# A change to a kernel

A Trainium2 kernel in Tile. Each change is traced through the code before it is run; then its result is given, and at the end why.

## The inputs

From the reference program:

~~~python
D_MODEL = 1024
BATCH = 1
SEQ = 256
DEPTH = 2
ATTN_HEADS = 16
HEAD_DIM = 64
ATTN_WIDTH = ATTN_HEADS * HEAD_DIM
IDX_HEADS = 8
IDX_DIM = 64
IDX_SCALE = (IDX_HEADS ** -0.5) * (IDX_DIM ** -0.5)
TOPK_MAX = 256
Q_BLOCK = 128
ROPE_THETA = 10000.0
D_INNER = 2 * D_MODEL
SSM_HEAD_DIM = 64
SSM_HEADS = D_INNER // SSM_HEAD_DIM
SSM_GROUPS = 4
HEADS_PER_GROUP = SSM_HEADS // SSM_GROUPS
D_STATE = 128
SSM_CONV = 4
SSM_CHUNK = 256
XBC_WIDTH = D_INNER + 2 * SSM_GROUPS * D_STATE
D_FF = 2816
FFN_CONV = 3
EPS = 1e-6
SPLITS = (ATTN_WIDTH, ATTN_WIDTH, ATTN_WIDTH, IDX_HEADS * IDX_DIM, IDX_DIM, IDX_HEADS,
          D_INNER, XBC_WIDTH, SSM_HEADS, D_MODEL, D_MODEL)
IN_WIDTH = sum(SPLITS)
SPLIT_POINTS = tuple(int(v) for v in np.cumsum(SPLITS)[:-1])
MLA_HEADS = 8
MLA_NOPE = 64
MLA_ROPE = 32
MLA_QK = MLA_NOPE + MLA_ROPE
MLA_V = 64
MLA_Q_RANK = 384
MLA_KV_RANK = 256
ROPE_BASE = 10000.0
GLA_HEADS = 4
GLA_DK = 64
GLA_DV = 128
GLA_GATE_RANK = 16
GLA_TAU = 16.0
def setup_inputs(seed=0):
    out = dict(first_inputs(seed))
    for name, value in second_inputs(seed + 1).items():
        if name != "x":
            out[name + "_2"] = value
    return out
def setup_inputs(seed=0):
    import zlib
    import numpy as np
    out = dict(_drawn_inputs(seed))
    spreads = {}
    factors = {'q_norm_g': 6.884,
     'k_norm_g': 6.712,
     'ssm_conv_b': 8.0,
     'd_skip': 3.078,
     'ffn_conv_b': 8.0,
     'norm1_g_2': 3.066,
     'mla_q_norm_g_2': 8.0,
     'mla_kv_norm_g_2': 8.0,
     'mla_q_head_g_2': 8.0,
     'mla_k_head_g_2': 8.0,
     'gla_b_gate_2': 3.114,
     'gla_out_g_2': 6.472,
     's5_lam_re_2': 64.0,
     's5_lam_im_2': 24.192,
     's5_b_re_2': 33.864,
     's5_b_im_2': 34.128,
     's5_c_re_2': 34.016,
     's5_c_im_2': 34.672,
     's5_log_dt_2': 25.488,
     's5_b_glu_2': 62.724,
     'gate_b_2': 8.0,
     'norm2_g_2': 4.225}
    for name, (base, spread) in spreads.items():
        noise = np.random.default_rng([zlib.crc32(name.encode()), seed]).standard_normal(out[name].shape)
        drawn = base * np.exp(spread * noise) if base else spread * noise
        out[name] = __import__('jax').numpy.asarray(drawn.astype(out[name].dtype))
    for name, factor in factors.items():
        out[name] = (out[name] * factor).astype(out[name].dtype)
    return out
~~~

## The kernel

This version passes the check below. Parts that the changes do not touch are left out, as marked.

~~~python
import math
from contextlib import ExitStack
import numpy as np
import concourse.bass as bass
import concourse.tile as tile
from concourse import mybir
from concourse._compat import with_exitstack
import concourse._compat as _compat
def _quiet(msg, *args, **kwargs):
    pass
_compat.warn_once_per_call_stack = _quiet
_compat.log.warn_once_per_call_stack = _quiet
F32 = mybir.dt.float32
F32R = mybir.dt.float32r
I32 = mybir.dt.int32
AF = mybir.ActivationFunctionType
OP = mybir.AluOpType
AX = mybir.AxisListType
EPS = 1e-6
RSQRT_BITS = 0x5F3759DF
T = 256
D = 1024
NEG = -3.0e38
SENT = -3.3e38
SPLIT_AT = -3.15e38
IDX_SCALE = (8 ** -0.5) * (64 ** -0.5)
TWO_PI = 2.0 * math.pi
MAGIC = 12582912.0
# ... lines 29 to 31 left out
PI_SAFE = 3.1415925
LOG1P = tuple(2.0 * x for x in (1.0, 0.33333158493, 0.20012426376, 0.13980713487, 0.14087332785))
SP = 1024
C_Q, C_K, C_V, C_IQ, C_IK, C_IW, C_Z, C_XBC, C_DT, C_GA, C_GM = (
    0, 1024, 2048, 3072, 3584, 3648, 3656, 5704, 8776, 8808, 9832)
E_CQ, E_CKV, E_KPE, E_GQ, E_GK, E_GV, E_GLR, E_GR, E_SU, E_GATE = (
    0, 384, 640, 672, 928, 1184, 1696, 1712, 2224, 2736)
def _slabs_t(name, l, col, kts, m=128):
    return [(name, l, kt * 128, col, m) for kt in kts]
ATTN_O = ((0, 0, 0, 1), (0, 1, 0, 1), (0, 1, 0, 1), (0, 0, 0, 1), (2, 0, 0, 0))
EARLY = (0, 4)
ADA_A = (range(16, 40), range(20, 40))
ADA_X = ((), ())
ADA_O = (range(40, 48), range(40, 48))
ADA_UP = range(8, 16)
ADA_O1 = range(8)
O_FREE = 32
ADA_DOWN = range(16, 20)
def weight_plan():
    plan = []
    def ada(l, cols):
        return [("ada", l, c) for c in cols]
    def mixed(slabs, extra):
        out, done = [], 0
        for i, s in enumerate(slabs):
            out.append(s)
            upto = len(extra) * (i + 1) // len(slabs)
            out += extra[done:upto]
            done = upto
        return out
# ... lines 62 to 146 left out
    out, stream, pos, col, parts = [], [], None, SP, 0
# ... lines 148 to 160 left out
def _cols(a):
    a = np.asarray(a).reshape(-1, 128)
    return np.ascontiguousarray(a.T)
def small_params(inp):
    items = []
    def add(key, a):
        items.append((key, a))
    for l in range(2):
# ... lines 169 to 179 left out
        add(("dtb", l), _cols(np.tile(np.asarray(inp["dt_bias"][l]), 4)))
        add(("alog", l), _cols(np.tile(np.asarray(inp["a_log"][l]), 4)))
# ... lines 182 to 190 left out
    at, n = {}, 0
    for key, a in items:
        at[key] = (n, a.shape[1])
        n += a.shape[1]
    return at, np.ascontiguousarray(np.concatenate([a for _, a in items], axis=1))
# ... lines 196 to 212 left out
    at, n = {}, 0
    for k, a in items.items():
        at[k] = (n, a.shape[1])
        n += a.shape[1]
    return at, np.ascontiguousarray(np.concatenate(list(items.values()), axis=1).astype(np.float32))
# ... lines 218 to 220 left out
    plan = weight_plan()
    places, stream = place(plan)
# ... lines 223 to 229 left out
    for s, at in zip(plan, places):
# ... lines 231 to 260 left out
class HL:
    def __init__(self, hi, lo, per=4):
        self.h, self.l, self.per = hi, lo, per
    def hi(self, k):
        return self.h[k // self.per][:, k % self.per, :]
    def lo(self, k):
        return self.l[k // self.per][:, k % self.per, :]
@with_exitstack
def program(ctx: ExitStack, tc: tile.TileContext, a, out, pp_at, cst_at):
    nc = tc.nc
    V, S, G, PE, SY = nc.vector, nc.scalar, nc.gpsimd, nc.tensor, nc.sync
    cpool = ctx.enter_context(tc.tile_pool(name="cpool", bufs=1))
    wpool = ctx.enter_context(tc.tile_pool(name="wpool", bufs=1))
    slots = ctx.enter_context(tc.tile_pool(name="slots", bufs=1))
    tmp = ctx.enter_context(tc.tile_pool(name="tmp", bufs=1))
    ps_mm = ctx.enter_context(tc.tile_pool(name="psmm", bufs=1, space=bass.MemoryType.PSUM))
    ps_x = ctx.enter_context(tc.tile_pool(name="psx", bufs=1, space=bass.MemoryType.PSUM))
    dram = ctx.enter_context(tc.tile_pool(name="dram", bufs=1, space=bass.MemoryType.DRAM))
    NSLOT = 21
    NFILL = 4
    PUP = 4
    PDN = 2
    LATE = 6
# ... lines 284 to 286 left out
    NTH = 2
    NSC = 2
    LAG = 2
    SHARE = {"w_ff2_2": 3, "w_ff1_2": 4, "w_ssm_o": 4, "w_out_2": 3}
    ADA_POOL = (3, 6, 9)
    CHAIN = 2
    SQ_PAIRS = (3, 3, 3, 3)
    SQ_ENG = G
    FF1_X = (4, 5)
    UP_X = (2,3)
    NORM_AT = (0, 3)
    cst = cpool.tile([128, a["cst"].shape[1]], F32, name="cst")
    pp = cpool.tile([128, a["pp"].shape[1]], F32, name="pp")
    ones = cpool.tile([128, 128], F32, name="ones")
    eps = cpool.tile([128, 1], F32, name="eps")
    hpi = cpool.tile([128, 1], F32, name="hpi")
    cact = slots.tile([128, 4, 256], F32, name="cact", tag="s4", bufs=NSLOT).rearrange("p a b -> p (a b)")
    S.dma_start(cact, bass.AP(tensor=a["c"].tensor, offset=a["c"].offset, ap=[[0, 128], [1, 1024]]))
    xns = [slots.tile([128, 4, 256], F32, name="xn", tag="s4", bufs=NSLOT) for _ in range(2)]
    xns = [x.rearrange("p a b -> p (a b)") for x in xns]
    for t in range(2):
        S.dma_start(xns[t], a["x"][t * 128:(t + 1) * 128])
    S.dma_start(cst, a["cst"])
    S.dma_start(pp, a["pp"])
    V.memset(ones, 1.0)
    V.memset(eps, EPS)
    V.memset(hpi, math.pi / 2)
    def C(key):
        o, n = cst_at[key]
        return cst[:, o:o + n]
    def P(key, j=None):
        o, n = pp_at[key]
        return pp[:, o:o + n] if j is None else pp[:, o + j:o + j + 1]
    ident = C("ident")
    def slot(dt=F32, name="s4"):
        return slots.tile([128, 4, 256], dt, name=name, tag="s4", bufs=NSLOT)
    def fill(name):
        return slots.tile([128, 4, 256], F32, name=name, tag="fill", bufs=NFILL)
    def t256(name="t256", dt=F32):
        return tmp.tile([128, 256], dt, name=name, tag="t256", bufs=N256)
    def t512(name="t512", dt=F32):
        return tmp.tile([128, 512], dt, name=name, tag="t512", bufs=N512)
    def t384(name):
        return tmp.tile([128, 384], F32, name=name, tag="t384", bufs=N384)
    def tiny(n, name="tiny"):
        return tmp.tile([128, n], F32, name=name, tag=f"tiny{n}", bufs={24: 1, 16: 4, 64: 1}.get(n, 8))
    def pmm():
        return ps_mm.tile([128, 512], F32, name="pmm", tag="pmm", bufs=4)
    def px():
        return ps_x.tile([128, 512], F32, name="px", tag="px", bufs=4)
    plan = weight_plan()
    places, stream = place(plan)
    AHEAD = 3
    NRAW = 5
    NHI = 4
    NLO = 3
    PRIO = 1500
    split = {}
    st = {"at": 0, "made": 0}
    until = {}
    wpos = [i for i, x in enumerate(stream) if x[0] == "w"]
    for k, i in enumerate(wpos):
        until[i] = wpos[k + AHEAD] if k + AHEAD < len(wpos) else len(stream) - 1
    first_use = {}
    for s, at in zip(plan, places):
        if at is not None:
            first_use.setdefault(at[0], s[0])
    def make(i):
        raw = wpool.tile([128, SP], F32, name="raw", tag="raw", bufs=NRAW)
        what = stream[i]
        with tc.high_priority(offset=PRIO):
            if what[0] == "w":
                st["load"] = SY.dma_start(raw, a["w"][what[1]]).ins
                hi = wpool.tile([128, SP], F32R, name="whi", tag="whi", bufs=NHI)
                lo = wpool.tile([128, SP], F32R, name="wlo", tag="wlo", bufs=NLO)
                S.activation(hi, raw, AF.Copy)
                name = first_use[i]
                eng = V if name in SHARE and what[1] % SHARE[name] == 0 else G
                eng.tensor_tensor(lo, raw, hi, OP.subtract)
                split[i] = (hi, lo)
            else:
                ada_part(raw, what[1], what[2])
    def need_ada(l, cols):
        for i, x in enumerate(stream):
            if x[0] == "ada" and x[1] == l and x[2] in cols:
                while st["made"] <= i:
                    make(st["made"])
                    st["made"] += 1
    def weight(n, name):
        while plan[st["at"]][0] == "ada":
            st["at"] += 1
        i = st["at"]
        assert plan[i][0] == name and plan[i][4] == n, (plan[i], name, n)
        pos, col = places[i]
        st["at"] += 1
        while st["made"] <= min(until[pos], len(stream) - 1):
            make(st["made"])
            st["made"] += 1
        hi, lo = split[pos]
        st["last"] = (pos, col, n)
        return hi[:, col:col + n], lo[:, col:col + n]
    def lin_t(name, src, kts, m=128, parts=(128,), n=T, ps=None):
        ps = pmm() if ps is None else ps
        kts = list(kts)
        for q, kt in enumerate(kts):
            if parts == (128,):
                wh, wl = weight(m, name)
            else:
                wh, wl = joined([(weight(c, name), st["last"])[1] for c in parts])
            PE.matmul(ps[:m, :n], wh, src.hi(kt), start=q == 0, stop=False)
            PE.matmul(ps[:m, :n], wh, src.lo(kt), start=False, stop=False)
            PE.matmul(ps[:m, :n], wl, src.hi(kt), start=False, stop=q == len(kts) - 1)
        return ps
    def joined(at):
        pos, col, n = at[0]
        for p, c, m in at[1:]:
            assert p == pos and c == col + n
            n += m
        hi, lo = split[pos]
        return hi[:, col:col + n], lo[:, col:col + n]
    def add_n(ps, src, kt, w, start, stop):
        n = w[0].shape[-1]
        for t in range(2):
            ts = slice(t * 128, t * 128 + 128)
            PE.matmul(ps[t][:, :n], src.hi(kt)[:, ts], w[0], start=start, stop=False)
            PE.matmul(ps[t][:, :n], src.hi(kt)[:, ts], w[1], start=False, stop=False)
            PE.matmul(ps[t][:, :n], src.lo(kt)[:, ts], w[0], start=False, stop=stop)
    def lin_n(name, src, kts, n):
        ps = [pmm(), pmm()]
        kts = list(kts)
        for q, kt in enumerate(kts):
            add_n(ps, src, kt, weight(n, name), q == 0, q == len(kts) - 1)
        return ps
    def evict(ps, dst, ss, at):
        S.activation(dst, ps, AF.Copy)
        sq = t512("sqn")
        S.activation(sq, ps, AF.Square)
        V.tensor_reduce(ss[:, at:at + 8], sq.rearrange("p (h d) -> p h d", d=64), AX.X, OP.add)
    def new_hl(n, name):
        k = (n + 3) // 4
        return HL([slot(F32R, name + "h") for _ in range(k)], [slot(F32R, name + "l") for _ in range(k)])
    def to_hl(dst, k, src, bias=None, scale=None, eng=None):
        if bias is not None:
            S.activation(dst.hi(k), src, AF.Identity, bias=bias)
            V.scalar_tensor_tensor(dst.lo(k), src, bias, dst.hi(k), OP.add, OP.subtract)
        elif scale is not None:
            S.activation(dst.hi(k), src, AF.Copy, scale=scale)
            V.scalar_tensor_tensor(dst.lo(k), src, scale, dst.hi(k), OP.mult, OP.subtract)
        else:
            S.activation(dst.hi(k), src, AF.Copy)
            (eng or V).tensor_tensor(dst.lo(k), src, dst.hi(k), OP.subtract)
    def rsqrt(v, n):
        q, r = tiny(n, "rq"), tiny(n, "rr")
        ri = r.bitcast(I32)
        V.tensor_scalar(ri, v.bitcast(I32), 1, None, OP.logical_shift_right)
        V.tensor_scalar(ri, ri, -1, RSQRT_BITS, OP.mult, OP.add)
        for _ in range(3):
            V.tensor_tensor(q, r, r, OP.mult)
            V.scalar_tensor_tensor(q, q, -0.5, v, OP.mult, OP.mult)
            V.scalar_tensor_tensor(r, q, 1.5, r, OP.add, OP.mult)
        return r
    def mean_eps(ss, n, width, eps_=EPS):
        v = tiny(n, "rv")
        V.tensor_scalar(v, ss, 1.0 / width, eps_, OP.mult, OP.add)
        return v
    def add_squares(ps, sq, first, last, col=0):
        for t in range(2):
            PE.matmul(ps[:, col + t:col + t + 1], sq[:, t * 128:(t + 1) * 128], ones[:, 0:1],
                      start=first and t == 0, stop=last, skip_group_check=True)
    def sumsq(tiles, ps=None, col=0, pairs=0):
        ps = px() if ps is None else ps
# ... lines 458 to 468 left out
    def spread(r, ps, col=0):
        for t in range(2):
            PE.matmul(ps[:, col + t * 128:col + (t + 1) * 128], r[:, t:t + 1].to_broadcast([128, 128]), ident,
                      start=True, stop=True)
        return ps[:, col:col + T]
    X = [slot(name="x"), slot(name="x")]
    def xt(j):
        return X[j // 4][:, j % 4, :]
    class Norm:
        def __init__(self, gcol=None, shift=None, late=0):
            self.ps, self.gcol = px(), gcol
            self.acc = tmp.tile([128, T], F32, name="nacc", tag="nacc", bufs=1)
            self.done, self.late, self.shift = 0, late, shift
            if shift is None:
                self.xg = None if gcol is None else new_hl(8, "xg")
            elif not late:
                self.room()
        def room(self):
            room = [[slot(dt, "xg").rearrange("p a b -> p (a b)")[:, :3 * (T + 2)].rearrange(
                "p (a b) -> p a b", a=3) for dt in (F32R, F32R)] for _ in range(3)]
            self.xg = HL([x for x, _ in room], [x for _, x in room], 3)
            for i, (x, y) in enumerate(room):
                n = min(3, 8 - 3 * i)
                s_ = self.shift[:, 3 * i:3 * i + n, None].to_broadcast([128, n, 2])
                S.activation(x[:, :n, T:], s_, AF.Copy)
                V.tensor_tensor(y[:, :n, T:], s_, x[:, :n, T:], OP.subtract)
        def add(self, j):
            sq = t256("sq") if j else self.acc
            S.activation(sq, xt(j), AF.Square)
            if 0 < j < 7:
                V.tensor_tensor(self.acc, self.acc, sq, OP.add)
            if j >= 6:
                add_squares(self.ps, self.acc if j == 6 else sq, j == 6, j == 7)
            if self.late and j == self.late:
                self.room()
            if self.gcol is not None and j >= self.late:
                for k in range(self.done, j + 1):
                    g = self.gcol[:, k:k + 1]
                    hi = self.xg.hi(k)[:, :T]
                    S.activation(hi, xt(k), AF.Identity, scale=g)
                    V.scalar_tensor_tensor(self.xg.lo(k)[:, :T], xt(k), g, hi, OP.mult, OP.subtract)
                self.done = j + 1
        def close(self):
            self.v = mean_eps(self.ps[:, :2], 2, D)
            self.r = tmp.tile([128, T], F32, name="nr", tag="nr", bufs=1)
            S.activation(self.r, spread(rsqrt(self.v, 2), px()), AF.Copy)
        def tile(self, h, j, gcol, shift=None):
            v = t256("nv")
            V.scalar_tensor_tensor(v, xt(j), gcol[:, j:j + 1], self.r, OP.mult, OP.mult)
            to_hl(h, j, v, None if shift is None else shift[:, j:j + 1])
    def reduce_angle(dst, ang, shape_like):
        n = shape_like("rn")
        V.tensor_scalar(n, ang, 1.0 / TWO_PI, MAGIC, OP.mult, OP.add)
        V.tensor_scalar(n, n, MAGIC, None, OP.subtract)
        V.scalar_tensor_tensor(dst, n, -CW1, ang, OP.mult, OP.add)
        V.scalar_tensor_tensor(dst, n, -CW2, dst, OP.mult, OP.add)
        V.scalar_tensor_tensor(dst, n, -CW3, dst, OP.mult, OP.add)
        V.tensor_scalar(dst, dst, PI_SAFE, -PI_SAFE, OP.min, OP.max)
    def sincos(sn, cs, r, scratch):
        S.activation(sn, r, AF.Sin)
        S.activation(scratch, r, AF.Abs)
        S.activation(cs, scratch, AF.Sin, bias=hpi, scale=-1.0)
    def log1pexp_neg(x, y, mk):
        e, z, z2 = mk("e"), mk("z"), mk("z2")
        S.activation(e, x, AF.Abs)
        S.activation(e, e, AF.Exp, scale=-1.0)
        V.tensor_scalar(z, e, 2.0, None, OP.add)
        V.reciprocal(z, z)
        V.tensor_tensor(z, z, e, OP.mult)
        V.tensor_tensor(z2, z, z, OP.mult)
        V.tensor_scalar(y, z2, LOG1P[4], None, OP.mult)
        for k in (3, 2, 1):
            V.scalar_tensor_tensor(y, y, LOG1P[k], z2, OP.add, OP.mult)
        V.scalar_tensor_tensor(y, y, LOG1P[0], z, OP.add, OP.mult)
    def transpose_to(dst, srcs, m, ncol):
        ps = px()
        for j, s in enumerate(srcs):
            PE.transpose(ps[:m, j * ncol:(j + 1) * ncol], s, ident[:ncol, :ncol])
        S.activation(dst, ps[:m, :len(srcs) * ncol].rearrange("p (j c) -> p j c", c=ncol), AF.Copy)
    cth = slot(name="cth").rearrange("p a b -> p (a b)")
    S.activation(cth, cact, AF.Tanh, scale=0.5)
    V.scalar_tensor_tensor(cact, cth, 1.0, cact, OP.add, OP.mult)
    mods = [cpool.tile([128, 48], F32, name=f"mod{l}") for l in range(2)]
    seg = [cpool.tile([128, 16, 4], F32, name=f"seg{l}") for l in range(2)]
# ... lines 553 to 557 left out
        at = col % 8 * 2 + col // 8
# ... lines 559 to 567 left out
    modb = [cpool.tile([128, 48], F32, name=f"modb{l}") for l in range(2)]
    gmod = [cpool.tile([128, 16], F32, name=f"gmod{l}") for l in range(2)]
    def ada_done(l, cols):
        if cols[0] < 16:
            V.tensor_reduce(mods[l][:, cols[0]:cols[-1] + 1:cols.step], seg[l][:, cols[0]:cols[-1] + 1:cols.step],
                            AX.X, OP.add)
        pick = lambda x: x[:, cols[0]:cols[-1] + 1:cols.step]
        V.tensor_tensor(pick(modb[l]), pick(mods[l]), pick(P(("b_ada", l))), OP.add)
    with tc.high_priority(offset=2 * PRIO):
        for t in range(2):
            xf = xns[t]
            for q in range(2):
                transpose_to(X[q][:, :, t * 128:(t + 1) * 128],
                             [xf[:, (q * 4 + j) * 128:(q * 4 + j + 1) * 128] for j in range(4)], 128, 128)
        norms = [Norm()]
        for j in range(8):
            norms[0].add(j)
    posi = cpool.tile([128, 2], I32, name="posi")
    S.dma_start(posi, a["pos"])
    posf = cpool.tile([128, 2], F32, name="posf")
    V.tensor_copy(posf, posi)
    rcos = cpool.tile([128, 2, 32], F32, name="rcos")
    rsin = cpool.tile([128, 2, 32], F32, name="rsin")
    ang = cpool.tile([128, 2, 32], F32, name="ang")
    for t in range(2):
        V.tensor_scalar(ang[:, t, :], C("inv"), posf[:, t:t + 1], None, OP.mult)
    angr = cpool.tile([128, 2, 32], F32, name="angr")
    reduce_angle(angr, ang, lambda n: tiny(64, n).rearrange("p (a b) -> p a b", a=2))
    sincos(rsin, rcos, angr, ang)
    def load_rows(ofs, n):
        rows = tmp.tile([128, 192], F32, name="rows", tag="rows", bufs=1)
        SY.dma_start(rows[:, :n], bass.AP(tensor=a["rows"].tensor, offset=a["rows"].offset + ofs,
                                          ap=[[0, 128], [1, n]]))
        return rows
    def gain_tables(rows, gofs, cos, sin, half, name):
        tb = tmp.tile([128, 4, 2, 32], F32, name=name, tag="gtab", bufs=2)
        g1 = rows[:, gofs:gofs + half][:, None, :].to_broadcast([128, 2, half])
        g2 = rows[:, gofs + half:gofs + 2 * half][:, None, :].to_broadcast([128, 2, half])
        for i, (c, g) in enumerate(((cos, g1), (sin, g2), (cos, g2), (sin, g1))):
            G.tensor_tensor(tb[:, i, :, :half], c, g, OP.mult)
        return tb
# ... lines 609 to 622 left out
    def attention(heads, qT, kT, scale, bias, vN, out_hl):
        for h0 in heads:
            pr = {}
            for t, hs in ((1, (h0, h0 + 2)), (1, (h0 + 1, h0 + 3)), (0, (h0, h0 + 2)), (0, (h0 + 1, h0 + 3))):
# ... lines 627 to 631 left out
                s = t512("sc") if t else tmp.tile([128, 256], F32, name="sc", tag="sc", bufs=NSC)
# ... lines 633 to 665 left out
    def scale1(l, ks):
        cs = slice(ks[0], ks[-1] + 1)
        ada_done(l, range(ks[0], 16, 8) if len(ks) == 1 else range(16))
        V.scalar_tensor_tensor(gmod[l][:, cs], modb[l][:, 8 + ks[0]:9 + ks[-1]], 1.0, P(("n1", l))[:, cs],
                               OP.add, OP.mult)
    def block1(l):
        nx = norms.pop()
        with tc.high_priority(offset=0 if l else 2 * PRIO):
# ... lines 674 to 679 left out
        for k in range(8):
# ... lines 681 to 683 left out
            elif k < EARLY[l]:
                sc, u = tiny(1, "sc"), t256("upre")
                S.activation(sc, first[k][:, T:T + 1], AF.Copy, scale=0.5)
                V.tensor_tensor(u, first[k][:, :T], nx.r, OP.mult)
                S.activation(ga[k // 4][:, k % 4, :], u, AF.Tanh, bias=sc, scale=0.5)
            nx.tile(h, k, g1, s1)
        rows = load_rows(l * 320, 128)
        wm = [joined([(weight(n, "w_in"), st["last"])[1] for n in (32, 64, 8)]) for _ in range(8)]
        ps, pn = px(), [[pmm(), pmm()] for _ in range(2)]
        for k in range(8):
            PE.matmul(ps[:104, :T], wm[k][0], h.hi(k), start=k == 0, stop=False)
            PE.matmul(ps[:104, :T], wm[k][0], h.lo(k), start=False, stop=False)
            PE.matmul(ps[:104, :T], wm[k][1], h.hi(k), start=False, stop=k == 7)
            for p_ in pn:
                add_n(p_, h, k, weight(512, "w_in"), k == 0, k == 7)
        misc = t256("misc")
        S.activation(misc[:104], ps[:104, :T], AF.Copy)
        mN = tmp.tile([128, 2, 104], F32, name="mN", tag="mN", bufs=1)
# ... lines 702 to 705 left out
        ss = {nm: tiny(32, "ss") for nm in "qk"}
# ... lines 707 to 712 left out
        dtcs = tmp.tile([64, 256], F32, name="dtcs", tag="dtcs", bufs=1)
# ... lines 714 to 728 left out
        dcN = tmp.tile([128, 2, 64], F32, name="dcN", tag="dcN", bufs=1)
        transpose_to(dcN, [dtcs[:, t * 128:(t + 1) * 128] for t in range(2)], 128, 64)
        csd = dram.tile([32, 256], F32, name=f"csd{l}")
# ... lines 732 to 747 left out
        bias = {}
        for t in (1, 0):
# ... lines 750 to 753 left out
            sc = tmp.tile([128, nk], F32, name="bias", tag=f"bias{t}", bufs=1)
# ... lines 755 to 766 left out
            for r in range(8):
                m8 = tiny(8, "m8")
                V.max(m8, sc)
                V.match_replace(sc, m8, sc, SENT)
            V.tensor_scalar(sc, sc, SPLIT_AT, NEG, OP.is_gt, OP.mult)
            V.tensor_tensor(sc, sc, cz, OP.min)
            bias[t] = sc
        TT = {}
        rs = {nm: rsqrt(mean_eps(ss[nm], 32, 64), 32) for nm in "qk"}
        for nm, gofs in (("q", 0), ("k", 64)):
            tb = gain_tables(rows, gofs, rcos, rsin, 32, "tb" + nm)
            TT[nm] = [slot(name=nm + "T"), slot(name=nm + "T")]
            for t in range(2):
                r = rs[nm][:, t * 16:(t + 1) * 16]
# ... lines 781 to 785 left out
                for q in range(2):
                    transpose_to(TT[nm][q][:, :, t * 128:(t + 1) * 128],
                                 [xr[:, (q * 4 + j) * 128:(q * 4 + j + 1) * 128] for j in range(4)], 128, 128)
        qT = lambda hh: TT["q"][hh // 8][64 * (hh % 2):64 * (hh % 2) + 64, (hh // 2) % 4, :]
        kT = lambda hh: TT["k"][hh // 8][64 * (hh % 2):64 * (hh % 2) + 64, (hh // 2) % 4, :]
        def conv(ps, kind, j, taps, dst):
            w = lambda i: P((kind + "w", l, i), j)
            S.activation(dst, ps, AF.Identity, bias=P((kind + "b", l), j), scale=w(taps - 1))
            for s in range(1, taps):
                V.scalar_tensor_tensor(dst[:, s:], ps[:, :T - s], w(taps - 1 - s), dst[:, s:], OP.mult, OP.add)
        def silu2(u):
            th = tmp.tile([128, 256], F32, name="th", tag="th", bufs=NTH)
            S.activation(th, u, AF.Tanh, scale=0.5)
            V.scalar_tensor_tensor(u, th, 1.0, u, OP.add, OP.mult)
# ... lines 800 to 824 left out
        ys = [None] * 4
        att = attention(range(0, 16, 4), qT, kT, 0.125, lambda t: bias[t],
                        lambda t, hh: vN[t][:, hh * 64:hh * 64 + 64], o)
        for n in range(16):
# ... lines 829 to 831 left out
            if j == 0:
                ys[g] = slot(name="xs")
            ps = lin_t("w_in", h, range(8))
            conv(ps[:, :T], "c", n, 4, ys[g][:, j, :])
            silu2(ys[g][:, j, :])
        for _ in att:
            pass
        y = HL([], [])
        def load_cs(g):
            out = []
            for half in range(2):
                csb = slot(name="csb")
                with tc.issue_after(st["load"]):
                    SY.dma_start(csb, bass.AP(tensor=csd.tensor, offset=csd.offset + g * 2048 + half * 1024,
                                              ap=[[0, 128], [256, 4], [1, 256]]))
                out.append(csb)
            return out
        def ssm_head(g):
            xs, xdt = ys[g], [t512("xdtn") for _ in range(2)]
            for t in range(2):
                pt = px()
                for j in range(4):
                    PE.transpose(pt[:, j * 128:(j + 1) * 128], xs[:, j, t * 128:(t + 1) * 128], ident)
                V.tensor_tensor(xdt[t].rearrange("p (h d) -> p h d", d=64), pt.rearrange("p (h d) -> p h d", d=64),
                                dcN[:, t, 32 + 8 * g:40 + 8 * g][:, :, None].to_broadcast([128, 8, 64]), OP.mult)
            return xdt
        def ssm_norm(g):
            xs = ys[g]
            r = rsqrt(mean_eps(sumsq([xs[:, j, :] for j in range(4)], pairs=SQ_PAIRS[g]), 2, 512, 16 * EPS), 2)
            yield
            r = spread(r, px())
            for j in range(4):
                V.scalar_tensor_tensor(xs[:, j, :], xs[:, j, :], P(("sg", l), g * 4 + j), r, OP.mult, OP.mult)
                if j == 0:
                    y.h.append(slot(F32R, "yh"))
                    y.l.append(slot(F32R, "yl"))
                to_hl(y, g * 4 + j, xs[:, j, :])
        def attn_out(n):
            for _ in range(n):
                j = next(outs)
                pa = lin_t("w_attn_o", o, range(8))
                gg = ga[j // 4][:, j % 4, :]
                V.scalar_tensor_tensor(gg, gg, 1.0, pa[:, :T], OP.add, OP.mult)
# ... lines 875 to 916 left out
        for _ in ssm_norm(3):
            pass
        attn_out(sum(ATTN_O[4]))
        mx = new_hl(8, "mx")
        for j in range(8):
            pa = lin_t("w_ssm_o", y, range(16))
            gg = gm[j // 4][:, j % 4, :]
# ... lines 924 to 929 left out
        V.scalar_tensor_tensor(g2, modb[l][:, 32:40], 1.0, P(("n2", l)), OP.add, OP.mult)
        nx = Norm(g2, s2)
        for j in range(8):
            ps = lin_t("w_out", mx, range(8))
            V.scalar_tensor_tensor(xt(j), ps[:, :T], modb[l][:, 16 + j:17 + j], xt(j), OP.mult, OP.add)
            nx.add(j)
        f = new_hl(22, "f")
        nx.close()
        first = [lin_t("w_up", nx.xg, range(8), n=T + 2, ps=px() if i in UP_X else None) for i in range(4 + len(UP_X))]
        h2 = new_hl(8, "h")
        us = []
        for j in range(8):
# ... lines 942 to 946 left out
            nx.tile(h2, j, g2, s2)
# ... lines 948 to 969 left out
        for j in range(8):
# ... lines 971 to 973 left out
            for _ in range(PDN):
                next(prep, None)
        for _ in prep:
            pass
    def s5_prep(l):
        flat = lambda x: x.rearrange("p a b -> p (a b)")
        lam = flat(slot(name="s5lam"))
        SY.dma_start(lam[:, 0:96], a["s5"][l][:, 0:96])
        b12, cc = flat(fill("s5b")), flat(slot(name="s5c"))
        SY.dma_start(b12, a["s5"][l][:, 96:1120])
        SY.dma_start(cc, a["s5"][l][:, 1120:2144])
        lre, lim, ldt = lam[:, 0:32], lam[:, 32:64], lam[:, 64:96]
# ... lines 986 to 990 left out
        step, re, im, th, lr = k32(), k32(), k32(), k32(), k32()
# ... lines 992 to 1050 left out
        gd = dram.tile([128, 128], F32, name=f"gd{l}")
# ... lines 1052 to 1059 left out
        S.activation(r4, re, AF.Exp, scale=4.0)
        yield
        kd = dram.tile([16, 32, 112], F32, name=f"kd{l}")
        wd = dram.tile([2, 128, 1024], F32, name=f"wd{l}")
        dpd = dram.tile([2, 128, 1024], F32, name=f"dpd{l}")
        phd = dram.tile([4, 128, 1024], F32, name=f"phd{l}")
        rd = dram.tile([128, 32], F32, name=f"rd{l}")
        s5_ready[l] = (kd, wd, dpd, phd, rd)
# ... lines 1068 to 1121 left out
    s5_ready = {}
    def s5_run(l, uT, ud):
# ... lines 1124 to 1126 left out
        yd = dram.tile([4, 2, 64, 256], F32, name=f"yd{l}")
# ... lines 1128 to 1130 left out
        def load_toep():
            with tc.issue_after(st["load"]):
                for e in range(2):
                    for j in range(4):
                        SY.dma_start(toep[e * 64 + j * 16:e * 64 + (j + 1) * 16],
                                     kd.rearrange("c (g e) x -> c e g x", e=2)[:, e, :, (3 - j) * 16:(3 - j) * 16 + 64])
        def load(q):
            if q % 2 == 0:
                w3, dp = (flat(fill(n)) for n in ("wst", "dpl"))
                held[:] = [w3.rearrange("p (g c) -> p g c", c=128), dp.rearrange("p (g c) -> p g c", c=64)]
            phs_ = flat(fill("phasel"))
            with tc.issue_after(st["load"]):
                if q % 2 == 0:
                    SY.dma_start(w3, wd[q // 2])
                SY.dma_start(phs_, phd[q])
                if q % 2 == 0:
                    SY.dma_start(dp, dpd[q // 2])
            return held[0], held[1], phs_
        held = []
# ... lines 1150 to 1208 left out
    def block2(l):
# ... lines 1210 to 1225 left out
        h = new_hl(8, "h")
        for j in range(8):
            nx.tile(h, j, nx.gcol)
        ps, v = px(), tiny(4, "cv")
        sums = (("cq", 3, "qng", 384), ("ckv", 2, "kvng", 256))
        for i, (nm, n, key, width) in enumerate(sums):
            sumsq([lat[nm][:, j, :] for j in range(n)], ps, 2 * i)
        for i, (nm, n, key, width) in enumerate(sums):
            V.scalar_tensor_tensor(v[:, 2 * i:2 * i + 2], ps[:, 2 * i:2 * i + 2], 1.0 / width, ve, OP.mult, OP.add)
        r4 = rsqrt(v, 4)
# ... lines 1236 to 1242 left out
        kpe = tmp.tile([128, 2, 48], F32, name="kpe", tag="kpe", bufs=1)
        transpose_to(kpe, [misc[:48, t * 128:(t + 1) * 128] for t in range(2)], 128, 48)
        uT, uj = slot(name="uT"), slot(name="uj")
        ud = dram.tile([4, 2, 4, 16, 4, 64], F32, name=f"ud{l}")
# ... lines 1247 to 1255 left out
            ps = lin_t(w, h, range(8))
            S.activation(gr[:, j, :], ps[:, :T], AF.Tanh, scale=0.5)
            V.scalar_tensor_tensor(gr[:, j, :], gr[:, j, :], 1.0, ps[:, :T], OP.add, OP.mult)
        steps = s5_run(l, uT, ud)
        rows = load_rows(l * 320 + 128, 192)
        src = []
        vs = flat(slot(name="mv")).rearrange("p (f t h d) -> p f t h d", f=2, t=2, d=64)
# ... lines 1263 to 1295 left out
        S.activation(en, bc, AF.Exp, scale=-1.0)
# ... lines 1297 to 1319 left out
        ob, oa = new_hl(4, "ob"), new_hl(4, "oa")
        def mla_heads(hf):
            TT = heads[hf]
# ... lines 1323 to 1345 left out
        def chains():
            for hf in range(2):
                yield from mla_heads(hf)
            yield from gla(l, eb, gqf, gkf, ke, gvN, gr, ob)
            for hf in range(2):
                yield from attention((4 * hf,), lambda hh: heads[hf]["q"][:96, hh % 4, :],
                                     lambda hh: heads[hf]["k"][:96, hh % 4, :], 96 ** -0.5,
                                     lambda t: C("caus")[:, 128 - 128 * t:],
                                     lambda t, hh: vs[:, hf, t, hh % 4], oa)
# ... lines 1355 to 1357 left out
        for n in range(24):
# ... lines 1359 to 1366 left out
            S.activation(gates[br][j // 4][:, j % 4, :], ps[:, :T], AF.Tanh,
                         bias=gbh[:, br * 8 + j:br * 8 + j + 1], scale=0.5)
        for _ in chain:
            pass
        def branch(br, nm, src_):
            for j in range(8):
                ps = lin_t(nm, src_, range(4))
                gg = gates[br][j // 4][:, j % 4, :]
                V.scalar_tensor_tensor(gg, gg, 1.0, ps[:, :T], OP.add, OP.mult)
                if br != 1:
                    g0 = gates[1][j // 4][:, j % 4, :]
                    V.tensor_tensor(g0, g0, gg, OP.add)
                if br == 2:
                    to_hl(mg, j, g0, scale=0.5)
        branch(1, "w_br_gla_2", ob)
        branch(0, "w_br_mla_2", oa)
        for _ in steps:
# ... lines 1384 to 1389 left out
        oc = new_hl(4, "oc")
        bgh = tiny(4, "bgh")
        V.tensor_scalar(bgh, P(("bglu", l)), 0.5, None, OP.mult)
        for j in range(4):
            ps = lin_t("s5_w_glu_2", yhl, range(4))
            t = t256("oc")
            S.activation(t, ps[:, :T], AF.Tanh, bias=bgh[:, j:j + 1], scale=0.5)
            V.scalar_tensor_tensor(t, t, 1.0, y5[:, j, :], OP.add, OP.mult)
            to_hl(oc, j, t, scale=0.5)
        mg = new_hl(8, "mg")
        branch(2, "w_br_s5_2", oc)
        nx = Norm(P(("m2", l)))
        for j in range(8):
            ps = lin_t("w_out_2", mg, range(8))
            V.tensor_tensor(xt(j), ps[:, :T], xt(j), OP.add)
            nx.add(j)
        nx.close()
        first = [lin_t("w_ff1_2", nx.xg, range(8), ps=px() if i in FF1_X else None) for i in range(4 + len(FF1_X))]
        h2 = new_hl(8, "h")
        for j in range(8):
            nx.tile(h2, j, nx.gcol)
# ... lines 1411 to 1422 left out
        for j in range(8):
            ps = lin_t("w_ff2_2", f, range(32))
            V.tensor_tensor(xt(j), ps[:, :T], xt(j), OP.add)
            if l == 0:
                nx.add(j)
    def gla(l, ef, gqf, gkf, ke, gvN, gr, ob):
        f512 = t512
        kN = f512("kN").rearrange("p (t c) -> p t c", t=2)
        for t in range(2):
# ... lines 1432 to 1490 left out
        for j in range(2):
# ... lines 1492 to 1497 left out
            for q in range(2):
                to_hl(ob, 2 * j + q, oo[:, q * 256:(q + 1) * 256], scale=0.5)
            yield
    for l in range(2):
        block1(l)
    for l in range(2):
        block2(l)
    ons = [slot(name="on") for _ in range(2)]
    for q in range(2):
        for t in range(2):
# ... lines 1508 to 1511 left out
def kernel(**inputs):
# ... lines 1513 to 1516 left out
    pp_at, _ = small_params({k: np.asarray(v) for k, v in inputs.items()})
    cst_at, _ = constants()
    aps, feed = {}, {}
    for name, v in arrays.items():
        feed[f"in_{name}"] = v
        aps[name] = nc.dram_tensor(f"in_{name}", v.shape, mybir.dt.from_np(v.dtype), kind="ExternalInput").ap()
    out = nc.dram_tensor("out_x", (1, T, D), F32, kind="ExternalOutput").ap()
# ... lines 1524 to 1528 left out
~~~

## The check

Each version is built for the chip and then run in the instruction-level simulator with its race detector on. The run must end, and the outputs must be finite and agree with the reference within bounds. A version can fail by a data race, a semaphore race, a deadlock, NaN or inf, wrong values, a read of memory that it has not written, or a refusal by the build. The simulator fills memory that was never written with NaN and refuses most reads of bytes that still belong to an earlier tile. Tile gives a tile its slot at its first write; tiles of one tag take their slots in the order in which the code first writes them, while other ready work may be reordered; a deadlock over slots is found when the kernel is built.

## Change 1, to the kernel above

~~~diff
--- before.py
+++ after.py
@@ -12,6 +12,7 @@
 _compat.log.warn_once_per_call_stack = _quiet
 F32 = mybir.dt.float32
 F32R = mybir.dt.float32r
+BF16 = mybir.dt.bfloat16
 I32 = mybir.dt.int32
 AF = mybir.ActivationFunctionType
 OP = mybir.AluOpType
@@ -265,6 +266,8 @@
         return self.h[k // self.per][:, k % self.per, :]
     def lo(self, k):
         return self.l[k // self.per][:, k % self.per, :]
+TAP = None
+STAGES = None
 @with_exitstack
 def program(ctx: ExitStack, tc: tile.TileContext, a, out, pp_at, cst_at):
     nc = tc.nc
@@ -276,6 +279,9 @@
     ps_mm = ctx.enter_context(tc.tile_pool(name="psmm", bufs=1, space=bass.MemoryType.PSUM))
     ps_x = ctx.enter_context(tc.tile_pool(name="psx", bufs=1, space=bass.MemoryType.PSUM))
     dram = ctx.enter_context(tc.tile_pool(name="dram", bufs=1, space=bass.MemoryType.DRAM))
+    def tap(name, ap):
+        if TAP is not None:
+            TAP(nc, name, ap)
     NSLOT = 21
     NFILL = 4
     PUP = 4
@@ -290,33 +296,39 @@
     SHARE = {"w_ff2_2": 3, "w_ff1_2": 4, "w_ssm_o": 4, "w_out_2": 3}
     ADA_POOL = (3, 6, 9)
     CHAIN = 2
+    PRIO = 1500
+    PP0 = 56
     SQ_PAIRS = (3, 3, 3, 3)
     SQ_ENG = G
     FF1_X = (4, 5)
     UP_X = (2,3)
     NORM_AT = (0, 3)
-    cst = cpool.tile([128, a["cst"].shape[1]], F32, name="cst")
-    pp = cpool.tile([128, a["pp"].shape[1]], F32, name="pp")
+    cst = [cpool.tile([128, n], F32, name=f"cst{n}") for n in (128, a["cst"].shape[1] - 128)]
+    pp = [cpool.tile([128, n], F32, name=f"pp{n}") for n in (PP0, a["pp"].shape[1] - PP0)]
     ones = cpool.tile([128, 128], F32, name="ones")
     eps = cpool.tile([128, 1], F32, name="eps")
     hpi = cpool.tile([128, 1], F32, name="hpi")
     cact = slots.tile([128, 4, 256], F32, name="cact", tag="s4", bufs=NSLOT).rearrange("p a b -> p (a b)")
-    S.dma_start(cact, bass.AP(tensor=a["c"].tensor, offset=a["c"].offset, ap=[[0, 128], [1, 1024]]))
     xns = [slots.tile([128, 4, 256], F32, name="xn", tag="s4", bufs=NSLOT) for _ in range(2)]
     xns = [x.rearrange("p a b -> p (a b)") for x in xns]
-    for t in range(2):
-        S.dma_start(xns[t], a["x"][t * 128:(t + 1) * 128])
-    S.dma_start(cst, a["cst"])
-    S.dma_start(pp, a["pp"])
+    with tc.high_priority(offset=3 * PRIO):
+        for t, q in enumerate((SY, S)):
+            q.dma_start(xns[t], a["x"][t * 128:(t + 1) * 128])
+        SY.dma_start(cst[0], a["cst"][:, :128])
+        S.dma_start(cact, bass.AP(tensor=a["c"].tensor, offset=a["c"].offset, ap=[[0, 128], [1, 1024]]))
+        S.dma_start(pp[0], a["pp"][:, :PP0])
+    S.dma_start(cst[1], a["cst"][:, 128:])
+    S.dma_start(pp[1], a["pp"][:, PP0:])
     V.memset(ones, 1.0)
     V.memset(eps, EPS)
     V.memset(hpi, math.pi / 2)
     def C(key):
         o, n = cst_at[key]
-        return cst[:, o:o + n]
+        return cst[1][:, o - 128:o - 128 + n] if o else cst[0]
     def P(key, j=None):
         o, n = pp_at[key]
-        return pp[:, o:o + n] if j is None else pp[:, o + j:o + j + 1]
+        p, o = (pp[0], o) if o < PP0 else (pp[1], o - PP0)
+        return p[:, o:o + n] if j is None else p[:, o + j:o + j + 1]
     ident = C("ident")
     def slot(dt=F32, name="s4"):
         return slots.tile([128, 4, 256], dt, name=name, tag="s4", bufs=NSLOT)
@@ -340,9 +352,8 @@
     NRAW = 5
     NHI = 4
     NLO = 3
-    PRIO = 1500
     split = {}
-    st = {"at": 0, "made": 0}
+    st = {"at": 0, "made": 0, "first": 0, "end": len(stream)}
     until = {}
     wpos = [i for i, x in enumerate(stream) if x[0] == "w"]
     for k, i in enumerate(wpos):
@@ -369,6 +380,8 @@
     def need_ada(l, cols):
         for i, x in enumerate(stream):
             if x[0] == "ada" and x[1] == l and x[2] in cols:
+                if i < st["first"]:
+                    make(i)
                 while st["made"] <= i:
                     make(st["made"])
                     st["made"] += 1
@@ -379,7 +392,7 @@
         assert plan[i][0] == name and plan[i][4] == n, (plan[i], name, n)
         pos, col = places[i]
         st["at"] += 1
-        while st["made"] <= min(until[pos], len(stream) - 1):
+        while st["made"] <= min(until[pos], st["end"] - 1):
             make(st["made"])
             st["made"] += 1
         hi, lo = split[pos]
@@ -475,8 +488,12 @@
     def xt(j):
         return X[j // 4][:, j % 4, :]
     class Norm:
-        def __init__(self, gcol=None, shift=None, late=0):
-            self.ps, self.gcol = px(), gcol
+        def __init__(self, gcol=None, shift=None, late=0, ss=None):
+            self.gcol = gcol
+            if ss is not None:
+                self.ss = ss
+                return
+            self.ss = px()[:, :2]
             self.acc = tmp.tile([128, T], F32, name="nacc", tag="nacc", bufs=1)
             self.done, self.late, self.shift = 0, late, shift
             if shift is None:
@@ -498,7 +515,7 @@
             if 0 < j < 7:
                 V.tensor_tensor(self.acc, self.acc, sq, OP.add)
             if j >= 6:
-                add_squares(self.ps, self.acc if j == 6 else sq, j == 6, j == 7)
+                add_squares(self.ss, self.acc if j == 6 else sq, j == 6, j == 7)
             if self.late and j == self.late:
                 self.room()
             if self.gcol is not None and j >= self.late:
@@ -509,7 +526,7 @@
                     V.scalar_tensor_tensor(self.xg.lo(k)[:, :T], xt(k), g, hi, OP.mult, OP.subtract)
                 self.done = j + 1
         def close(self):
-            self.v = mean_eps(self.ps[:, :2], 2, D)
+            self.v = mean_eps(self.ss, 2, D)
             self.r = tmp.tile([128, T], F32, name="nr", tag="nr", bufs=1)
             S.activation(self.r, spread(rsqrt(self.v, 2), px()), AF.Copy)
         def tile(self, h, j, gcol, shift=None):
@@ -542,6 +559,7 @@
         V.scalar_tensor_tensor(y, y, LOG1P[0], z, OP.add, OP.mult)
     def transpose_to(dst, srcs, m, ncol):
         ps = px()
+        w = 512 // len(srcs) if len(srcs) > 4 else 128
         for j, s in enumerate(srcs):
             PE.transpose(ps[:m, j * ncol:(j + 1) * ncol], s, ident[:ncol, :ncol])
         S.activation(dst, ps[:m, :len(srcs) * ncol].rearrange("p (j c) -> p j c", c=ncol), AF.Copy)
@@ -573,15 +591,20 @@
                             AX.X, OP.add)
         pick = lambda x: x[:, cols[0]:cols[-1] + 1:cols.step]
         V.tensor_tensor(pick(modb[l]), pick(mods[l]), pick(P(("b_ada", l))), OP.add)
+    stages = STAGES or ["b10", "b11", "b20", "b21"]
     with tc.high_priority(offset=2 * PRIO):
         for t in range(2):
             xf = xns[t]
             for q in range(2):
                 transpose_to(X[q][:, :, t * 128:(t + 1) * 128],
                              [xf[:, (q * 4 + j) * 128:(q * 4 + j + 1) * 128] for j in range(4)], 128, 128)
-        norms = [Norm()]
-        for j in range(8):
-            norms[0].add(j)
+        sqs = tiny(8, "xsq").rearrange("p (t q) -> p t q", t=2)
+        sqx = slot(name="sqx").rearrange("p a b -> p (a b)")
+        for t in range(2):
+            for q in range(4):
+                S.activation(sqx[:, :256], xns[t][:, q * 256:(q + 1) * 256], AF.Square, accum_out=sqs[:, t, q:q + 1])
+        norms = [Norm(P(("m1", int(stages[0][2]))) if stages[0][1] == "2" else None, ss=tiny(2, "xss"))]
+        V.tensor_reduce(norms[0].ss, sqs, AX.X, OP.add)
     posi = cpool.tile([128, 2], I32, name="posi")
     S.dma_start(posi, a["pos"])
     posf = cpool.tile([128, 2], F32, name="posf")
@@ -687,6 +710,7 @@
                 V.tensor_tensor(u, first[k][:, :T], nx.r, OP.mult)
                 S.activation(ga[k // 4][:, k % 4, :], u, AF.Tanh, bias=sc, scale=0.5)
             nx.tile(h, k, g1, s1)
+        tap(f"h1_{l}", [h.hi(k) for k in range(8)])
         rows = load_rows(l * 320, 128)
         wm = [joined([(weight(n, "w_in"), st["last"])[1] for n in (32, 64, 8)]) for _ in range(8)]
         ps, pn = px(), [[pmm(), pmm()] for _ in range(2)]
@@ -771,6 +795,7 @@
             V.tensor_scalar(sc, sc, SPLIT_AT, NEG, OP.is_gt, OP.mult)
             V.tensor_tensor(sc, sc, cz, OP.min)
             bias[t] = sc
+            tap(f"bias{t}_{l}", [bias[t]])
         TT = {}
         rs = {nm: rsqrt(mean_eps(ss[nm], 32, 64), 32) for nm in "qk"}
         for nm, gofs in (("q", 0), ("k", 64)):
@@ -788,6 +813,7 @@
                                  [xr[:, (q * 4 + j) * 128:(q * 4 + j + 1) * 128] for j in range(4)], 128, 128)
         qT = lambda hh: TT["q"][hh // 8][64 * (hh % 2):64 * (hh % 2) + 64, (hh // 2) % 4, :]
         kT = lambda hh: TT["k"][hh // 8][64 * (hh % 2):64 * (hh % 2) + 64, (hh // 2) % 4, :]
+        tap(f"qT_{l}", [TT["q"][j // 4][:, j % 4, :] for j in range(8)])
         def conv(ps, kind, j, taps, dst):
             w = lambda i: P((kind + "w", l, i), j)
             S.activation(dst, ps, AF.Identity, bias=P((kind + "b", l), j), scale=w(taps - 1))
@@ -836,6 +862,7 @@
             silu2(ys[g][:, j, :])
         for _ in att:
             pass
+        tap(f"oat_{l}", [o.hi(k) for k in range(8)])
         y = HL([], [])
         def load_cs(g):
             out = []
@@ -917,6 +944,7 @@
         for _ in ssm_norm(3):
             pass
         attn_out(sum(ATTN_O[4]))
+        tap(f"y_{l}", [ys[k // 4][:, k % 4, :] for k in range(16)])
         mx = new_hl(8, "mx")
         for j in range(8):
             pa = lin_t("w_ssm_o", y, range(16))
@@ -933,6 +961,7 @@
             ps = lin_t("w_out", mx, range(8))
             V.scalar_tensor_tensor(xt(j), ps[:, :T], modb[l][:, 16 + j:17 + j], xt(j), OP.mult, OP.add)
             nx.add(j)
+        tap(f"xm_{l}", [xt(k) for k in range(8)])
         f = new_hl(22, "f")
         nx.close()
         first = [lin_t("w_up", nx.xg, range(8), n=T + 2, ps=px() if i in UP_X else None) for i in range(4 + len(UP_X))]
@@ -975,6 +1004,7 @@
                 next(prep, None)
         for _ in prep:
             pass
+        tap(f"xf_{l}", [xt(k) for k in range(8)])
     def s5_prep(l):
         flat = lambda x: x.rearrange("p a b -> p (a b)")
         lam = flat(slot(name="s5lam"))
@@ -1226,6 +1256,7 @@
         h = new_hl(8, "h")
         for j in range(8):
             nx.tile(h, j, nx.gcol)
+        tap(f"h2_{l}", [h.hi(k) for k in range(8)])
         ps, v = px(), tiny(4, "cv")
         sums = (("cq", 3, "qng", 384), ("ckv", 2, "kvng", 256))
         for i, (nm, n, key, width) in enumerate(sums):
@@ -1256,6 +1287,9 @@
             ps = lin_t(w, h, range(8))
             S.activation(gr[:, j, :], ps[:, :T], AF.Tanh, scale=0.5)
             V.scalar_tensor_tensor(gr[:, j, :], gr[:, j, :], 1.0, ps[:, :T], OP.add, OP.mult)
+        if l not in s5_ready:
+            for _ in s5_prep(l):
+                pass
         steps = s5_run(l, uT, ud)
         rows = load_rows(l * 320 + 128, 192)
         src = []
@@ -1368,6 +1402,8 @@
                          bias=gbh[:, br * 8 + j:br * 8 + j + 1], scale=0.5)
         for _ in chain:
             pass
+        tap(f"ob_{l}", [ob.hi(k) for k in range(4)])
+        tap(f"oa_{l}", [oa.hi(k) for k in range(4)])
         def branch(br, nm, src_):
             for j in range(8):
                 ps = lin_t(nm, src_, range(4))
@@ -1396,6 +1432,7 @@
             S.activation(t, ps[:, :T], AF.Tanh, bias=bgh[:, j:j + 1], scale=0.5)
             V.scalar_tensor_tensor(t, t, 1.0, y5[:, j, :], OP.add, OP.mult)
             to_hl(oc, j, t, scale=0.5)
+        tap(f"oc_{l}", [oc.hi(k) for k in range(4)])
         mg = new_hl(8, "mg")
         branch(2, "w_br_s5_2", oc)
         nx = Norm(P(("m2", l)))
@@ -1403,6 +1440,7 @@
             ps = lin_t("w_out_2", mg, range(8))
             V.tensor_tensor(xt(j), ps[:, :T], xt(j), OP.add)
             nx.add(j)
+        tap(f"xm2_{l}", [xt(k) for k in range(8)])
         nx.close()
         first = [lin_t("w_ff1_2", nx.xg, range(8), ps=px() if i in FF1_X else None) for i in range(4 + len(FF1_X))]
         h2 = new_hl(8, "h")
@@ -1425,6 +1463,7 @@
             V.tensor_tensor(xt(j), ps[:, :T], xt(j), OP.add)
             if l == 0:
                 nx.add(j)
+        tap(f"xf2_{l}", [xt(k) for k in range(8)])
     def gla(l, ef, gqf, gkf, ke, gvN, gr, ob):
         f512 = t512
         kN = f512("kN").rearrange("p (t c) -> p t c", t=2)
@@ -1498,10 +1537,17 @@
             for q in range(2):
                 to_hl(ob, 2 * j + q, oo[:, q * 256:(q + 1) * 256], scale=0.5)
             yield
-    for l in range(2):
-        block1(l)
-    for l in range(2):
-        block2(l)
+    start = {"b10": ("w_in", 0), "b11": ("w_in", 1), "b20": ("w_in_2", 0), "b21": ("w_in_2", 1)}
+    order = ["b10", "b11", "b20", "b21"]
+    at = [next(i for i, x in enumerate(plan) if x[:2] == start[k]) for k in order]
+    first, last = order.index(stages[0]), order.index(stages[-1])
+    if first:
+        st["at"] = at[first]
+        st["made"] = st["first"] = places[at[first]][0]
+    if last < 3:
+        st["end"] = max(x[0] for x in places[:at[last + 1]] if x is not None) + 1
+    for s in stages:
+        (block1 if s[1] == "1" else block2)(int(s[2]))
     ons = [slot(name="on") for _ in range(2)]
     for q in range(2):
         for t in range(2):
~~~

### Trace

1. The hunks, in order.
 - `BF16`, `TAP = None`, `STAGES = None` and `tap` are added. No instruction comes from them directly.
 - `PRIO` moves up and `PP0 = 56` is new. `cst` and `pp` become lists of two tiles each in `cpool`.
 - The loads of `xns`, `cact`, `cst` and `pp` are reordered, split between the SY and S queues, and partly raised to `3 * PRIO`.
 - `C` and `P` choose between the two tiles.
 - `st` gets `first` and `end`, which `need_ada` and `weight` use.
 - `Norm` takes `ss`, and `self.ps` becomes `self.ss`.
 - `transpose_to` gets an unused `w`.
 - The first norm is built from ScalarE squares with `accum_out`. It touches `sqs` (tag tiny8), `sqx` (tag s4) and `xss` (tag tiny2).
 - `tap` calls appear throughout. A guarded `s5_prep` is added. The final loops become a staged driver.

2. `cst` and its names. `[128, n]` is made for n = 128 and for the remainder, under names `cst128` and `cst<rest>`. A shared name would put two live tiles into one slot of a `bufs=1` pool, so could the remainder also be 128? `C("caus")[:, 128 - 128 * t:]` at t=0 starts at column 128, and for a `[128, 128]` causal block must reach 256. With `inv` beside it (its product fills `[128, 32]`) the remainder exceeds 128. The names differ.

3. `C`. For `ident`, offset 0 returns `cst[0]`, all 128 columns, loaded from `a["cst"][:, :128]`. Other keys return `cst[1][:, o - 128:...]`, loaded from `a["cst"][:, 128:]`, so source column o lands at o - 128. This needs `ident` to be the first item; the body of `constants` is left out. The printed uses want `ident` 128 wide (`PE.transpose(..., ident)` with 128-column inputs), which matches the cut. An unsliced tile as an operand already occurs, as in `S.activation(hi, raw, AF.Copy)`.

4. `P`. Keys with o < 56 come from `pp[0]`, the others from `pp[1]` at o - 56. Could a key straddle 56? `modb` is `[128, 48]` and receives `P(("b_ada", l))`, so that key has 48 columns. `gmod` uses `P(("n1", l))[:, cs]` with eight columns. 48 + 8 = 56 fits a first group of `b_ada` and `n1`. The opening `add` lines are left out, so the order is not proven, but no printed line contradicts the boundary.

5. Space. 128 columns are 512 bytes and 56 columns are 224 bytes, both multiples of 32. The split therefore adds no padding per partition over the single tiles. tiny2 and tiny8 already exist as tags through `rsqrt(..., 2)` and `m8`. `sqx` shares tag s4.

6. Loads. t=0 goes on SY into `xns[0]`, t=1 on S into `xns[1]`. Each is its own `[128, 1024]` tile. `cst[0]` goes on SY; `cact` and `pp[0]` on S. The Trainium skill (DMA: Bandwidth & Descriptors) states that two DMAs are not ordered by their queue and that only the full completion count means the data landed. Does any consumer rely on queue order? Consumers are tile operations, each depending on its own tile's writer, and the destinations are disjoint. The lower-priority loads of `cst[1]` and `pp[1]` have no inputs, so urgent work can only delay them.

7. Slots of tag s4 at the start. First writes in code order are xn, xn, cact, cth, X[0], X[1], sqx: seven of 21. Is `sqx` able to hold up the chain? Its accessors are eight ScalarE writes whose only input is `xns`. It is released once they finish, before any attention or SSM tile is needed. No cycle arises from it.

8. The squares by hand.
 - t=0, q=0: input `xns[0][:, 0:256]`, output `sqx[:, :256]`, sum into `sqs[:, 0, 0:1]`.
 - t=0, q=3: input columns 768 to 1023, sum into `sqs[:, 0, 3:4]`.
 - t=1, q=3: sum into `sqs[:, 1, 3:4]`, the eighth column of the tiny8 tile.
 All eight columns are written before the reduce. The eight writes to `sqx` overlap each other, but nothing reads them and Tile tracks write-after-write.

9. Is `accum_out` legal here, and does it start fresh? The ScalarE page of the Trainium skill gives ACTIVATE an accumulator output that sums the fp32 results along the free dimension. The operands are SBUF, fp32 and 128 partitions. The skill does not say in terms that the sum restarts for each instruction. Eight separate destination columns show the intended per-instruction sum.

10. Layout against the old path. `add_squares` formed `ps[:, t]` as the sum of squares over features for token t*128 + partition. `xns[t]` has tokens on partitions and 1024 features on the free axis. `V.tensor_reduce(norms[0].ss, sqs, AX.X, OP.add)` reduces `[128, 2, 4]` to `[128, 2]`, giving the same quantity in the same place. `mean_eps(self.ss, 2, D)` divides by 1024 either way. Only fp32 rounding order changes.

11. The early return in `Norm.__init__`. It sets only `gcol` and `ss`; `done`, `late`, `shift`, `acc` and `xg` are absent. Which reads follow? `add` is no longer called on this object. `close` needs only `ss`; `tile` uses `self.r` and arguments. For l=0, `elif k < EARLY[l]` is never true since `EARLY = (0, 4)`, and the old object had `xg = None`, which no matmul could use. Lines 674 to 679 are left out; a bare `nx.xg` or `nx.ps` there would fail at build, and nothing printed shows one.

12. Later norms. `self.ss = px()[:, :2]`, then `add_squares(self.ss, ...)` writes columns 0:1 and 1:2 with `start` true only at j=6, t=0. The column indices and the bank are as before. The start flag clears the bank's bits, the other column's first write then overwrites, and j=7 adds to both. Closed by `start=first and t == 0`.

13. Life of `xss`. It is written once and read in `close`. The tag has eight buffers, and the next tiny2 tiles are `rv`, `rq`, `rr`, made after that read is traced. `xsq` dies at the reduce.

14. Weight stream. With `STAGES` None, `stages` has four entries, so `first` = 0 and `last` = 3. `if first:` and `if last < 3:` are both skipped. `st["first"]` = 0 makes `i < st["first"]` false always. `st["end"] - 1` equals `len(stream) - 1`. The `at` list still runs: each `next` needs a plan entry with `x[:2]` equal to ("w_in", l) or ("w_in_2", l). ("w_in", l) is consumed by `weight(n, "w_in")`. The name "w_in_2" lies in left-out lines; it agrees with the E_ offsets and the `_2` naming, but is unproven.

15. `if l not in s5_ready`. Each `block1(l)` drains `prep`, and `s5_prep` sets `s5_ready[l]`. The creation of `prep` is left out. If it is made for each l, the guard is false in both `block2` calls. `s5_ready = {}` runs before any block, so the name exists.

16. `tap` arguments are evaluated although `TAP` is None. `[ys[k // 4][:, k % 4, :] for k in range(16)]` needs four groups: `ys[g] = slot(name="xs")` fills them. `ob`, `oa` and `oc` are `new_hl(4, ...)` with range(4). `TT["q"]` has two tiles for eight j. Slices emit no instruction and touch no slot.

17. Driver order: b10, b11, b20, b21 call `block1(0)`, `block1(1)`, `block2(0)`, `block2(1)`, exactly the old order. The program-level names `first`, `last`, `at` do not disturb `block1`, which assigns its own `first`.

18. Weighing. No fault appears in the printed lines. The riskiest new access is the accumulator write into `sqs` followed by the reduce. It closes on eight distinct written columns and on `V.tensor_reduce(norms[0].ss, sqs, AX.X, OP.add)` matching the old token layout. The remaining doubt lies in left-out lines, among them the cut at 56, a hidden use of an absent `Norm` attribute, and the name "w_in_2". The forecast is a pass.

Verdict before the run: it passes the check (chance of passing: 87 in 100).

### Result

The version passed the check.

## Why change 1 passed

A near version deadlocked:

~~~text
DeadlockException: Deadlock detected!
Tile cst_76 (needed by I-90, InstDMACopy from kernel.py::320) is waiting for a slot of tag 'cst' (without tag= or offset=, a tile's tag is its name) of pool 'cpool' (bufs=1); all of that tag's slots are held by cst_75.
Tile pp_78 (needed by I-91, InstDMACopy from kernel.py::321) is waiting for a slot of tag 'pp' (without tag= or offset=, a tile's tag is its name) of pool 'cpool' (bufs=1); all of that tag's slots are held by pp_77.
Tile rows_8441 (needed by I-8442, InstDMACopy from kernel.py::622) is waiting for a slot of tag 'rows' (without tag= or offset=, a tile's tag is its name) of pool 'tmp' (bufs=1); all of that tag's slots are held by rows_395.
[cut]
~~~

From that version to this one:

~~~diff
--- before.py
+++ after.py
@@ -304,6 +304,6 @@
     UP_X = (2,3)
     NORM_AT = (0, 3)
-    cst = [cpool.tile([128, n], F32, name="cst") for n in (128, a["cst"].shape[1] - 128)]
-    pp = [cpool.tile([128, n], F32, name="pp") for n in (PP0, a["pp"].shape[1] - PP0)]
+    cst = [cpool.tile([128, n], F32, name=f"cst{n}") for n in (128, a["cst"].shape[1] - 128)]
+    pp = [cpool.tile([128, n], F32, name=f"pp{n}") for n in (PP0, a["pp"].shape[1] - PP0)]
     ones = cpool.tile([128, 128], F32, name="ones")
     eps = cpool.tile([128, 1], F32, name="eps")
~~~

The place that could most easily have broken is the split of the two constant tiles in `cpool`, which is opened with `bufs=1`. Both tiles of each pair are live at the same time, since `C` and `P` read either one. A tile without `tag=` or `offset=` takes its name as its tag, as the message states, so two live tiles of one name would need two slots where one exists.

The lines `name=f"cst{n}"` and `name=f"pp{n}"` give each tile of a pair its own name, and so its own tag and slot. That holds as long as the two widths of a pair differ.

The near version wrote `name="cst"` and `name="pp"` for both tiles of a pair. Its message ties to that directly: `cst_76`, needed by I-90, waits for the slot of tag 'cst' held by `cst_75`, and `pp_78`, needed by I-91, waits for the one held by `pp_77`. These are the second tiles, written by the loads of `cst[1]` and `pp[1]`. Their first tiles are still to be read, by work that itself waits for the second tiles, so the slots are never freed. The `rows_8441` entry is likely a consequence: the holder `rows_395` cannot be released while instructions behind the stuck constants wait.

The rule comes from the message and the Tile allocation of one slot per tag at `bufs=1`.

The trace in hindsight. The forecast was right. Step 2 decided it: it named the shared-name hazard in a `bufs=1` pool and closed it with the differing names for `cst`. It did not run the same test for `pp`; there the first width is 56 and the name is likewise built from the width.

Step 7 holds: `cact` is first written after both `xns`, and the count is seven of 21. Step 13 is false in a detail: `mean_eps` makes `rv` before the read of `xss`, and the instruction that reads `xss` is the one that first writes `rv`, so both are live at once. The eight buffers of tiny2 make this harmless.

Steps 3, 4, 11, 14 and 15 rested on left-out lines: `ident` first, the cut at 56, no other use of absent `Norm` attributes, the name "w_in_2", and `prep` for each layer. The pass settles that these do no harm in this build. Step 9's fresh accumulator sum is settled for the simulator only; on a chip it is not run.

To carry over. When one long-lived tile in a `bufs=1` pool is split into several made in a comprehension, check that each gets its own tag (without `tag=` or `offset=`, its name) or that the tiles' own `bufs=` covers them all, for every pair that was split.
